# A change to a kernel

A Trainium2 kernel in raw Bass. Each change is traced through the code before it is run; then its result is given, and at the end why.

## The inputs

From the reference program:

~~~python
D_MODEL = 1024
BATCH = 1
SEQ = 512
DEPTH = 2
EPS = 1e-6
ROPE_THETA = 10000.0
NEG = -1e30
TINY = 1e-30
Q_BLOCK = 128
NSA_HEADS = 8
NSA_KV_GROUPS = 2
NSA_HEAD_DIM = 64
CMP_BLOCK = 32
CMP_STRIDE = 16
CMP_HIDDEN = 4 * NSA_HEAD_DIM
SLC_BLOCK = 64
SLC_TOPK = 16
N_LOCAL_FORCED = 2
FORCE_BONUS = 1e4
SLC_Q_BLOCK = 64
WINDOW = 512
MLA_HEADS = 8
MLA_Q_LORA = 256
MLA_KV_LORA = 128
MLA_NOPE = 64
MLA_ROPE = 32
MLA_V = 64
D_FF = 4 * D_MODEL
NSA_Q_COLS = NSA_HEADS * NSA_HEAD_DIM
NSA_KV_COLS = 2 * NSA_KV_GROUPS * NSA_HEAD_DIM
NSA_GATE_COLS = 3 * NSA_HEADS
IN_SPLITS = (NSA_Q_COLS, NSA_KV_COLS, NSA_KV_COLS, NSA_KV_COLS, NSA_GATE_COLS,
             MLA_Q_LORA, MLA_KV_LORA, MLA_ROPE, D_MODEL, D_MODEL)
IN_COLS = sum(IN_SPLITS)
kernel_name = 'hybrid_nsa_mla_gated_block'
_gather_bg = jax.vmap(jax.vmap(lambda t, i: t[i]))
_drawn_inputs = setup_inputs
def setup_inputs(seed: int = 0) -> dict:
    key = jax.random.key(seed)
    ks = jax.random.split(key, 20)
    L = DEPTH
    hd = NSA_HEAD_DIM
    def nrm(k, shape, scale):
        return jax.random.normal(k, shape, jnp.float32) * scale
    def gain(k, shape):
        return 1.0 + nrm(k, shape, 0.02)
    return {
        'x': nrm(ks[0], (BATCH, SEQ, D_MODEL), 1.0),
        'attn_norm': gain(ks[1], (L, D_MODEL)),
        'w_in': nrm(ks[2], (L, D_MODEL, IN_COLS), D_MODEL ** -0.5),
        'cmp_pe': nrm(ks[3], (L, 2, CMP_BLOCK, hd), 0.1),
        'cmp_w1': nrm(ks[4], (L, 2, CMP_BLOCK * hd, CMP_HIDDEN), (CMP_BLOCK * hd) ** -0.5),
        'cmp_w2': nrm(ks[5], (L, 2, CMP_HIDDEN, hd), CMP_HIDDEN ** -0.5),
        'nsa_w_o': nrm(ks[6], (L, NSA_Q_COLS, D_MODEL), NSA_Q_COLS ** -0.5),
        'mla_q_norm': gain(ks[7], (L, MLA_Q_LORA)),
        'mla_kv_norm': gain(ks[8], (L, MLA_KV_LORA)),
        'mla_w_uq': nrm(ks[9], (L, MLA_Q_LORA, MLA_HEADS * (MLA_NOPE + MLA_ROPE)), MLA_Q_LORA ** -0.5),
        'mla_w_ukv': nrm(ks[10], (L, MLA_KV_LORA, MLA_HEADS * (MLA_NOPE + MLA_V)), MLA_KV_LORA ** -0.5),
        'mla_w_o': nrm(ks[11], (L, MLA_HEADS * MLA_V, D_MODEL), (MLA_HEADS * MLA_V) ** -0.5),
        'w_out': nrm(ks[12], (L, D_MODEL, D_MODEL), D_MODEL ** -0.5),
        'mlp_norm': gain(ks[13], (L, D_MODEL)),
        'w_up': nrm(ks[14], (L, D_MODEL, D_FF), D_MODEL ** -0.5),
        'w_down': nrm(ks[15], (L, D_FF, D_MODEL), D_FF ** -0.5),
        'final_norm': gain(ks[16], (D_MODEL,)),
    }
def setup_inputs(seed=0):
    import zlib
    import numpy as np
    out = dict(_drawn_inputs(seed))
    spreads = {}
    factors = {'attn_norm': 8.0,
     'cmp_pe': 2.711,
     'mla_q_norm': 8.0,
     'mla_kv_norm': 8.0,
     'final_norm': 2.846}
    for name, (base, spread) in spreads.items():
        noise = np.random.default_rng([zlib.crc32(name.encode()), seed]).standard_normal(out[name].shape)
        drawn = base * np.exp(spread * noise) if base else spread * noise
        out[name] = jnp.asarray(drawn.astype(out[name].dtype))
    for name, factor in factors.items():
        out[name] = (out[name] * factor).astype(out[name].dtype)
    return out
~~~

## The kernel

This version passes the check below. Parts that the changes do not touch are left out, as marked.

~~~python
from contextlib import ExitStack
import concourse.bass as bass
from concourse import mybir
F32 = mybir.dt.float32
R32 = mybir.dt.float32r
BF16 = mybir.dt.bfloat16
ACT = mybir.ActivationFunctionType
ALU = mybir.AluOpType
AX = mybir.AxisListType
P = 128
L = 2
S = 512
# ... lines 13 to 24 left out
PREFIX = [("Q", 0), ("GATE", 0), ("Q", 1), ("GATE", 1), ("Q", 2), ("GATE", 2), ("Q", 3), ("GATE", 3), ("KS", 0), ("GATE", 4),
          ("KW", 0), ("GATE", 5), ("KC", 0), ("GATE", 6), ("VC", 0), ("GATE", 7), ("V", 0), ("W1", 0), ("V", 1), ("W1", 1),
          ("MISC", 0), ("W1", 2), ("CQ", 0), ("W1", 3), ("CQ", 1), ("W1", 4), ("CQ", 2), ("W1", 5), ("GATE", 8),
          ("W1", 6), ("GATE", 9), ("W1", 7), ("GATE", 10), ("W2K", 0), ("GATE", 11), ("W2V", 0), ("GATE", 12),
          ("GATE", 13), ("GATE", 14), ("GATE", 15)]
UNIT = {item: u for u, item in enumerate(PREFIX)}
U_MLA = len(PREFIX)
U_WO = U_MLA + PAIRS
U_OUT = U_WO + KT
U_MLP = U_OUT + KT
QUARTERS = 4
U_QUARTER = 2 * KT
NU = U_MLP + QUARTERS * U_QUARTER
TILE = {item: g for g, item in enumerate(p for p in PREFIX if p[0] in ("Q", "GATE", "KS", "KW", "KC", "VC", "MISC", "CQ"))}
G_MLA = len(TILE)
G_OUT = G_MLA + 4 * PAIRS
G_MLP = G_OUT + KT
# ... lines 42 to 47 stand in the diff
NSA_JOBS = [(t, e, br, qt) for t in range(PAIRS) for e in range(2) for br in range(2) for qt in reversed(range(QT))]
MLA_JOBS = [(t, e, 0, qt) for t in range(PAIRS) for e in range(2) for qt in reversed(range(QT))]
JOBS = NSA_JOBS + MLA_JOBS
NJ, NSA_NJ = len(JOBS), len(NSA_JOBS)
NSA_PASSES = NSA_NJ // QT
NHP = NJ // QT
PT_STEP = 384
PT_LEN = 3 * PT_STEP + S
LAG_SUM, LAG_T, LAG_SPLIT, LAG_PV, LAG_O = 1, 3, 4, 6, 7
STEPS = NJ + LAG_O
FR = 4
QK_STEP = {NSA_NJ // 2 + 10: 0, NSA_NJ + 3: 1, NSA_NJ + 11: 2, NSA_NJ + 19: 3}
V_STEP = {NSA_NJ // 2 + 14: 0, NSA_NJ + 9: 1, NSA_NJ + 17: 2, NSA_NJ + 25: 3}
QK_AFTER = [NSA_NJ // 2, NSA_NJ, NSA_NJ + 8, NSA_NJ + 16]
# ... lines 62 to 66 left out
class Chain:
    def __init__(self, eng, sem):
        self.eng, self.sem, self.n = eng, sem, 0
    def restart(self):
        self.eng.sem_clear(self.sem)
        self.n = 0
    def mark(self, ins):
        ins.then_inc(self.sem, 1)
        self.n += 1
    def wait(self):
        self.eng.wait_ge(self.sem, self.n)
def build(nc, units, params, x_in, tables, cf32, cmasks, gates_dram, out):
    ctx = ExitStack()
    with ctx:
# ... lines 81 to 84 left out
        def sem(name):
            return ctx.enter_context(nc.semaphore(name))
        x = sb("x", [P, KT, S], F32)
        stage = sb("stage", [P, 2, 1024], F32)
        wsplit = sb("wsplit", [P, 2, 2, 1024], R32)
# ... lines 90 to 92 left out
        pcT = sb("pcT", [P, 2, 2, S], R32)
        cn = sb("cn", [P, 2, 3, S], R32)
        vblk = sb("vblk", [P, 2, 4, P], R32)
        F = sb("F", [P, 8, S], F32)
# ... lines 97 to 101 left out
        constb = sb("constb", [P, 3, P], BF16)
        ones = sb("ones", [P, P], F32)
        par_all = sb("par_all", [P, L * NPAR + KT], F32)
# ... lines 105 to 110 left out
        sums = sb("sums", [P, 4], F32)
        rsum = sb("rsum", [P, 4], F32)
# ... lines 113 to 117 left out
        MV = [pcT[:, 0, :, :], area[:, 8192:9216].rearrange("p (c n) -> p c n", c=2)]
# ... lines 119 to 121 left out
        HK = area_b[:, 4096:4352].rearrange("p (c j n) -> p c j n", c=2, j=2)
        kcmp = area_b[:, S + PT_STEP:S + PT_STEP + 4 * NC].rearrange("p (c n) -> p c n", c=2)
        HV = area_b[:, 4352:5376].rearrange("p (c j g n) -> p c j g n", c=2, j=2, g=2)
        ident, mask01 = constf[:, 0, :], constf[:, 1, :].rearrange("p (q n) -> p q n", q=QT)
        identb, causal = constb[:, 0, :], constb[:, 1, :]
        cmask = constb[:, 2, :].rearrange("p (q n) -> p q n", q=QT)
        cosN, sinN, tabM = rope[:, 0, :], rope[:, 1, :], rope[:, 2, :]
        G = [bank("G0"), bank("G1")]
        SB = [bank("S0"), bank("S1")]
        TP = [bank("T0"), bank("T1")]
        O = [bank("O0"), bank("O1")]
        def sems(*names):
            return [sem(n) for n in names]
# ... lines 135 to 140 stand in the diff
                return t[:, 0:qt + 1, qt * P:(qt + 1) * P]
            t = PT[:, slot, c, P:P + QT * PT_STEP].rearrange("p (k n) -> p k n", n=PT_STEP)
            return t[:, 0:QT, 2 * P:3 * P]
        def tp_view(i, qt):
            return TP[i][:, 0:(qt + 1) * P].rearrange("p (k n) -> p k n", n=P)
        def output_of(j):
            t, e, br, qt = JOBS[j]
            if j < NSA_NJ:
                return t, (e, br, qt) == (1, 1, 0), slice(0, P), slice(0, P), t
            return PAIRS + 2 * t + e, qt == 0, slice(0, HD), slice(HD * e, HD * e + HD), PAIRS + t
# ... lines 151 to 156 stand in the diff
        s_gfree = sem("s_gfree")
        s_par = sem("s_par")
        s_sq, s_sqadd = sems("s_sq", "s_sqadd")
        s_ms, s_rms, s_rs = sems("s_ms", "s_rms", "s_rs")
        s_xhi, s_xlo = sems("s_xhi", "s_xlo")
        s_rot, s_roped = sems("s_rot", "s_roped")
        s_rhi, s_rlo, s_kl = sems("s_rhi", "s_rlo", "s_kl")
        s_vz, s_vhi, s_vlo = sems("s_vz", "s_vhi", "s_vlo")
        s_cc, s_tb, s_tbhi, s_tblo = sems("s_cc", "s_tb", "s_tbhi", "s_tblo")
        s_tgT, s_tg, s_gt = sems("s_tgT", "s_tg", "s_gt")
        s_pe1, s_swap, s_kpe = sems("s_pe1", "s_swap", "s_kpe")
        s_csq, s_csum, s_cms, s_crms = sems("s_csq", "s_csum", "s_cms", "s_crms")
        s_cf, s_chi, s_clo = sems("s_cf", "s_chi", "s_clo")
        s_ty = sem("s_ty")
        s_gst = sem("s_gst")
        s_gld = sems("s_gld0", "s_gld1")
        s_ht, s_hs, s_hT, s_hThi, s_hTlo = sems("s_ht", "s_hs", "s_hT", "s_hThi", "s_hTlo")
        s_kchi, s_kclo = sems("s_kchi", "s_kclo")
        s_cs, s_cmax, s_cexp, s_cw = sems("s_cs", "s_cmax", "s_cexp", "s_cw")
        s_cT, s_cThi, s_cTlo = sems("s_cT", "s_cThi", "s_cTlo")
        s_scores, s_max, s_exp, s_rsum, s_scl = sems("s_scores", "s_max", "s_exp", "s_rsum", "s_scl")
        s_trans, s_phi, s_plo = sems("s_trans", "s_phi", "s_plo")
        s_pv = sem("s_pv")
        s_ohi, s_olo = sems("s_ohi", "s_olo")
        s_mready, s_mhi, s_mlo = sems("s_mready", "s_mhi", "s_mlo")
        s_mab, s_mg, s_mghi, s_mglo = sems("s_mab", "s_mg", "s_mghi", "s_mglo")
        s_hsq, s_hhi, s_hlo = sems("s_hsq", "s_hhi", "s_hlo")
        s_fin, s_out = sems("s_fin", "s_out")
        s_stand = sem("s_stand")
        s_carry = sem("s_carry")
        s_dvec = sem("s_dvec")
        block = ctx.enter_context(nc.Block())
        @block.sync
        def _(sp):
            sp.dma_start(stage[:, 0, :], units[0]).then_inc(s_w[0], 16)
            sp.dma_start(stage[:, 1, :], units[1]).then_inc(s_w[1], 16)
            with sp.Fori(1, L * NU // 2 + 1) as i:
                for s in range(2):
                    sp.wait_ge(s_wlo, i * 2 + (s - 1))
                    sp.dma_start(stage[:, s, :], units[bass.ds(i * 2 + s, 1)].rearrange("o p n -> (o p) n"))\
                        .then_inc(s_w[s], 16)
            for m in range(KT):
                sp.wait_ge(s_fin, m + 1)
                sp.dma_start(out[m], final[m]).then_inc(s_out, 16)
            sp.wait_ge(s_w[0], 16 * (L * NU // 2 + 1))
            sp.wait_ge(s_w[1], 16 * (L * NU // 2 + 1))
# ... lines 203 to 216 stand in the diff
                for c in range(2):
                    for br in range(2):
                        zeros = VN[:, c, br, :, :].rearrange("p t (z n) -> p t z n", n=HD)
                        ins = pool.memset(zeros[:, :, 0:5:2, :].bitcast(F32), 0.0)
                ins.then_inc(s_vz, 1)
                for item in PREFIX:
                    if item in ROPED:
                        r = ROPED.index(item)
                        pool.wait_ge(s_gfree, l * NG + (TILE[item] + 1 + GFREE0))
                        if r >= 2:
                            pool.wait_ge(s_roped, l * 7 + (r - 1))
                        if r == 0:
                            pool.wait_ge(s_vz, l + 1)
# ... lines 230 to 236 left out
                    if item[0] == "GATE":
                        i = item[1]
# ... lines 239 to 241 left out
                    if item in (("GATE", 4), ("GATE", 5)):
                        r = item[1]
                        pool.wait_ge(s_rot, l * 7 + (r + 1))
                        pool.wait_ge(s_rhi, l * 6 + (r + 1))
                        for gr in range(2):
                            src = F[64 * gr:64 * gr + 64, 3 + r % 2, :]
                            for half in range(2):
                                ins = pool.tensor_tensor(KN[64 * half:64 * half + 64, r - 4, gr, 1, :], src,
                                                         KN[64 * gr:64 * gr + 64, r - 4, gr, 0, :], ALU.subtract)
                        ins.then_inc(s_kl, 1)
                pool.wait_ge(s_rot, l * 7 + 7)
                for j, (t, e, br, qt) in enumerate(JOBS):
                    pool.wait_ge(s_rsum, l * NJ + (j + 1))
# ... lines 255 to 257 left out
                    pool.tensor_scalar(p, p, rsum[:, j % 4:j % 4 + 1], gt[:, qt, col:col + 1] if gated else None,
                                       ALU.mult, ALU.mult if gated else ALU.bypass).then_inc(s_scl, 1)
                pool.wait_ge(s_gst, (l + 1) * (16 * NGATE))
                for m in range(KT):
                    if m < 2:
                        pool.wait_ge(s_plo, l * NJ + NJ)
                    else:
                        pool.wait_ge(s_mab, l * KT + (m - 1))
                    pool.sem_inc(s_stand, 1)
                    pool.dma_start(F[:, m % 2, :], gates_dram[m]).then_inc(s_gld[m % 2], 16)
                    pool.dma_start(F[:, 2 + m % 2, :], gates_dram[KT + m]).then_inc(s_gld[m % 2], 16)
                with pool.Fori(0, QUARTERS) as f:
                    for m in range(KT):
                        pool.wait_ge(s_gfree, l * NG + f * U_QUARTER + (G_MLP + m + 1 + GFREE0))
                        if m >= 2:
                            pool.wait_ge(s_hlo, l * (QUARTERS * KT) + f * KT + (m - 1))
                        pool.tensor_tensor(F[:, m % 2, :], Y[:, m % 2, :], Y[:, m % 2, :], ALU.mult)\
                            .then_inc(s_hsq, 1)
        @block.scalar
        def _(act):
# ... lines 278 to 285 stand in the diff
                    act.wait_ge(s_sqadd, n * KT + (m - 1))
                act.activation(F[:, m % 2, :], x[:, m, :], ACT.Square).then_inc(s_sq, 1)
                act.activation(xg[:, 0, m, :], x[:, m, :], ACT.Copy, scale=gain).then_inc(s_xhi, 1)
            def root(n, columns):
                act.wait_ge(s_ms, n + 1)
                if columns:
                    act.activation(rc[:, 2, :], TP[0][:, 0:QT], ACT.Sqrt, scale=1.0 / D, bias=eps)
                act.activation(F[:, 3, :], SB[0][:, :], ACT.Sqrt, scale=1.0 / D, bias=eps).then_inc(s_rms, 1)
            def jobs(l):
                for i in range(STEPS):
                    if i in QK_STEP:
                        mla_begin(l, QK_STEP[i])
                    if i - 2 in QK_STEP:
                        mla_q(l, QK_STEP[i - 2])
# ... lines 300 to 304 left out
                    if 0 <= j < NJ:
                        hp, qt = j // QT, JOBS[j][3]
                        act.wait_ge(s_trans, l * NJ + (j + 1))
                        if hp >= 2:
                            act.wait_ge(s_pv, l * NHP + (hp - 1))
                        act.activation(pt_view(hp % 2, 0, qt), tp_view(j % 2, qt), ACT.Copy).then_inc(s_phi, 1)
                    if i < NJ:
                        w = (JOBS[i][3] + 1) * P
                        act.wait_ge(s_max, l * NJ + (i + 1))
                        act.activation(prob(i, w), SB[i % 2][:, 0:w], ACT.Exp, bias=nmx[:, i % 4:i % 4 + 1],
                                       accum_out=sums[:, i % 4:i % 4 + 1]).then_inc(s_exp, 1)
                    j = i - LAG_O
                    if j >= 0:
                        n, last, src, dst, tile = output_of(j)
                        if last:
                            act.wait_ge(s_pv, l * NHP + (j // QT + 1))
                            act.activation(xg[dst, 0, tile, :], O[n % 2][src, :], ACT.Copy).then_inc(s_ohi, 1)
            def mla_begin(l, p):
                s = p % 2
                split_hi(l * (NU // 2), U_MLA + p + 1)
                act.wait_ge(s_scores, l * NJ + QK_AFTER[p])
                if p < 2:
                    for e in range(2):
                        ins = act.activation(MK[64:128, s, e, 0, :], kpe[64:128, :], ACT.Copy)
                    ins.then_inc(s_mhi, 1)
            def mla_q(l, p):
                for e in range(2):
                    act.wait_ge(s_gfree, l * NG + (G_MLA + 4 * p + e + 1 + GFREE0))
                    act.activation(MQ[:, p % 2, e, 0, :], Y[:, e, :], ACT.Copy, scale=MLA_SCALE).then_inc(s_mhi, 1)
            def mla_k(l, p):
                act.wait_ge(s_mready, l * 12 + (3 * p + 3))
                for e in range(2):
                    ins = act.activation(MK[0:64, p % 2, e, 0, :], G[0][64 * e:64 * e + 64, :], ACT.Copy)
                ins.then_inc(s_mhi, 1)
            def mla_v(l, p):
                act.wait_ge(s_pv, l * NHP + V_AFTER[p])
                act.wait_ge(s_wused, l * NU + (U_MLA + p + 1 + WUSED0))
                act.activation(MV[p % 2][:, 0, :], G[1][:, :], ACT.Copy).then_inc(s_mhi, 1)
# ... lines 343 to 352 stand in the diff
                def ahead(u):
                    split_hi(half, u + 1)
                def q_hi(r):
                    act.wait_ge(s_roped, l * 7 + (r + 1))
                    q = F[:, 3 + r % 2, :]
                    act.activation(QS[0:64, 2 * r, :], q[0:64], ACT.Copy, scale=NSA_SCALE)
                    act.activation(QS[64:128, 2 * r + 1, :], q[64:128], ACT.Copy, scale=NSA_SCALE).then_inc(s_rhi, 1)
                def k_hi(br):
                    act.wait_ge(s_roped, l * 7 + (5 + br))
                    for gr in range(2):
                        k = F[64 * gr:64 * gr + 64, 3 + br, :]
                        for hf in range(2):
                            ins = act.activation(KN[64 * hf:64 * hf + 64, br, gr, 0, :], k, ACT.Copy)
                    ins.then_inc(s_rhi, 1)
                def v_hi():
                    act.wait_ge(s_rs, l * 2 + 1)
                    act.wait_ge(s_wused, l * NU + (UNIT["V", 1] + 1 + WUSED0))
                    for tt in range(QT):
                        src = SB[tt // 2][:, 256 * (tt % 2):256 * (tt % 2) + 256]
                        src = src.rearrange("p (b g n) -> p b g n", b=2, g=2)
                        for br in range(2):
                            dst = VN[:, 0, br, tt, :].rearrange("p (z n) -> p z n", n=HD)
                            ins = act.activation(dst[:, 1:4:2, :], src[:, br], ACT.Copy, scale=rc[:, 0, tt:tt + 1])
                    ins.then_inc(s_vhi, 1)
                def copies(kind):
# ... lines 378 to 384 left out
                    for gr in range(2):
                        act.activation(F[0:64, 5 + gr, :], src[64 * gr:64 * gr + 64, :], ACT.Copy)
                        ins = act.activation(F[64:128, 5 + gr, 0:S - 1], src[64 * gr:64 * gr + 64, 1:S], ACT.Copy)
                    ins.then_inc(s_cc, 1)
                def blocks_hi(kind):
                    act.wait_ge(s_tb, l * 2 + (kind + 1))
                    act.activation(TB[:, kind, 0, :, :].rearrange("p j n -> p (j n)"), tbf, ACT.Copy)\
# ... lines 392 to 396 left out
                def swap_key():
                    act.wait_ge(s_pe1, l + 1)
                    act.activation(F[64:96, 4, :], kpe[96:128, :], ACT.Copy)
                    act.activation(F[96:128, 4, :], kpe[64:96, :], ACT.Copy).then_inc(s_swap, 1)
# ... lines 401 to 409 left out
                def c_hi():
                    for c in range(3):
                        act.wait_ge(s_cf, l * 3 + (c + 1))
                        act.activation(cn[:, 0, c, :], F[:, c, :], ACT.Copy).then_inc(s_chi, 1)
                def hidden(kind):
                    act.wait_ge(s_wused, l * NU + (UNIT["W1", 4 * kind + 3] + 1 + WUSED0))
                    act.activation(F[0:64, 7, 256 * kind:256 * kind + 256], O[kind][0:64, 0:256], ACT.Tanh, scale=0.5)\
                        .then_inc(s_ht, 1)
                def hidden_hi(kind):
                    act.wait_ge(s_hT, l * 2 + (kind + 1))
                    hT = TP[kind][:, 0:128]
                    if kind == 0:
                        act.activation(HK[:, 0, :, :].rearrange("p j n -> p (j n)"), hT, ACT.Copy, scale=0.5)\
                            .then_inc(s_hThi, 1)
                    else:
                        dst = HV[:, 0, :, :, :].rearrange("p j g (r n) -> p (j g) r n", n=NC)
                        src = hT.rearrange("p (a n) -> p a n", n=NC).unsqueeze(2).broadcast_to([P, 4, 4, NC])
                        act.activation(dst, src, ACT.Copy, scale=0.5).then_inc(s_hThi, 1)
                def kc_hi():
                    act.wait_ge(s_wused, l * NU + (UNIT["W2K", 0] + 1 + WUSED0))
                    act.activation(kcmp[:, 0, :], SB[0][:, 0:64], ACT.Copy).then_inc(s_kchi, 1)
                def vc_hi():
                    act.wait_ge(s_wused, l * NU + (UNIT["W2V", 0] + 1 + WUSED0))
                    for gr in range(2):
                        for b in range(4):
                            dst = vblk[32 * b:32 * b + 32, 0, 2 * gr + b // 2, 64 * (b % 2):64 * (b % 2) + 64]
                            ins = act.activation(dst, SB[1][32 * b:32 * b + 32, 64 * gr:64 * gr + 64], ACT.Copy)
                    ins.then_inc(s_kchi, 1)
                def compressed_exp():
                    for i in range(2):
                        act.wait_ge(s_cmax, l * 2 + (i + 1))
# ... lines 441 to 448 stand in the diff
                    if (name, i) == ("V", 0):
                        copies(1)
                    if (name, i) == ("MISC", 0):
                        v_hi()
                        blocks_hi(1)
                    if (name, i) == ("CQ", 1):
                        hidden(0)
                        nsa_gates()
                        swap_key()
                    if (name, i) == ("CQ", 2):
                        hidden_hi(0)
                    if (name, i) == ("W1", 5):
                        c_squares()
# ... lines 462 to 481 left out
                for gr in range(2):
                    act.wait_ge(s_cT, l * 2 + (gr + 1))
                    act.activation(pcT[:, gr, 0, :], TP[gr][:, :], ACT.Copy).then_inc(s_cThi, 1)
                jobs(l)
                for m in range(KT):
                    ahead(U_WO + m)
                    act.wait_ge(s_mg, l * KT + (m + 1))
                    act.activation(H[:, 0, m, :], F[:, 6 + m % 2, :], ACT.Copy, scale=0.5).then_inc(s_mghi, 1)
                for m in range(KT):
                    ahead(U_OUT + m)
                    square(l * 2 + 1, m, l * NG + (G_OUT + m + 1 + GFREE0), par[:, PR_MLP + m:PR_MLP + m + 1])
                def up(f):
                    for m in range(KT):
                        split_hi(l * (NU // 2) + f * KT, U_MLP + m + 1)
# ... lines 496 to 498 left out
                        act.activation(H[:, 0, m, :], Y[:, m % 2, :], ACT.Square).then_inc(s_hhi, 1)
                up(0)
                with act.Fori(0, QUARTERS - 1) as f:
                    for m in range(KT):
                        split_hi(l * (NU // 2) + f * KT, U_MLP + KT + m + 1)
                    up(f + 1)
                for m in range(KT):
                    split_hi(l * (NU // 2) + (QUARTERS - 1) * KT, U_MLP + KT + m + 1)
                    square(l * 2 + 2, m, (l + 1) * NG + (GFREE0 - KT + m + 1), nextgain[:, m:m + 1])
            root(L * 2, False)
        @block.vector
        def _(dve):
            chain = Chain(dve, s_dvec)
# ... lines 512 to 518 stand in the diff
            def norm_sum(n, m, gain):
                dve.wait_ge(s_sq, n * KT + (m + 1))
                if m == 0:
                    dve.tensor_copy(F[:, 2, :], F[:, 0, :]).then_inc(s_sqadd, 1)
                else:
                    dve.wait_ge(s_sqadd, n * KT + m)
                    dve.tensor_tensor(F[:, 2, :], F[:, 2, :], F[:, m % 2, :], ALU.add).then_inc(s_sqadd, 1)
                dve.wait_ge(s_xhi, n * KT + (m + 1))
                rest(xg[:, 1, m, :], x[:, m, :], gain, xg[:, 0, m, :]).then_inc(s_xlo, 1)
            def norm_end(n, columns):
                dve.wait_ge(s_rms, n + 1)
                if columns:
                    chain.mark(dve.reciprocal(rc[:, 0, :], rc[:, 2, :]))
# ... lines 532 to 538 stand in the diff
                    if i in QK_STEP:
                        mla_begin(l, QK_STEP[i])
                    if i - 1 in QK_STEP:
                        mla_rotate(l, QK_STEP[i - 1])
                    if i - 2 in QK_STEP:
                        mla_q(l, QK_STEP[i - 2])
                    if i - 4 in QK_STEP:
# ... lines 546 to 560 stand in the diff
                        dve.wait_ge(s_phi, l * NJ + (j + 1))
                        dve.tensor_tensor(pt_view(slot, 1, qt), tp_view(j % 2, qt), pt_view(slot, 0, qt), ALU.subtract)\
                            .then_inc(s_plo, 1)
                    j = i - LAG_O
                    if j >= 0:
                        n, last, src, dst, tile = output_of(j)
                        if last:
                            dve.wait_ge(s_ohi, l * NOUT + (n + 1))
                            dve.tensor_tensor(xg[dst, 1, tile, :], O[n % 2][src, :], xg[dst, 0, tile, :], ALU.subtract)\
                                .then_inc(s_olo, 1)
            def mla_begin(l, p):
                s = p % 2
                split_lo(l * (NU // 2), U_MLA + p + 1)
                if p < 2:
                    dve.wait_ge(s_mhi, l * NMHI + (MHI0[p] + 1))
                    for e in range(2):
                        ins = dve.tensor_tensor(MK[64:128, s, e, 1, :], kpe[64:128, :], MK[64:128, s, e, 0, :],
                                                ALU.subtract)
# ... lines 579 to 582 left out
                    dve.tensor_tensor(Y[:, e, :], G[e][:, :], tabM, ALU.mult).then_inc(s_gfree, 1)
            def mla_q(l, p):
                for e in range(2):
                    dve.wait_ge(s_mhi, l * NMHI + (MHI0[p] + (1 if p < 2 else 0) + e + 1))
                    rest(MQ[:, p % 2, e, 1, :], Y[:, e, :], MLA_SCALE, MQ[:, p % 2, e, 0, :]).then_inc(s_mlo, 1)
            def mla_k(l, p):
                s = p % 2
                dve.wait_ge(s_mhi, l * NMHI + (MHI0[p] + (1 if p < 2 else 0) + 3))
                for e in range(2):
                    ins = dve.tensor_tensor(MK[0:64, s, e, 1, :], G[0][64 * e:64 * e + 64, :], MK[0:64, s, e, 0, :],
                                            ALU.subtract)
                ins.then_inc(s_gfree, 1)
            def mla_v(l, p):
                dve.wait_ge(s_mhi, l * NMHI + (MHI0[p] + (5 if p < 2 else 4)))
# ... lines 597 to 607 stand in the diff
                    split_lo(half, u + 1)
                def evac(item, dst):
                    dve.wait_ge(s_wused, l * NU + (UNIT[item] + 1 + WUSED0))
                    dve.tensor_tensor(dst, G[TILE[item] % 2][:, :], rs[:, :], ALU.mult).then_inc(s_gfree, 1)
                def own(item):
                    dve.wait_ge(s_gfree, l * NG + (TILE[item] + 1 + GFREE0))
                def q_lo(r):
                    dve.wait_ge(s_rhi, l * 6 + (r + 1))
                    q = F[:, 3 + r % 2, :]
                    rest(QS[64:128, 2 * r, :], q[0:64], NSA_SCALE, QS[0:64, 2 * r, :])
                    rest(QS[0:64, 2 * r + 1, :], q[64:128], NSA_SCALE, QS[64:128, 2 * r + 1, :]).then_inc(s_rlo, 1)
                def rotated(r):
                    dve.wait_ge(s_rot, l * 7 + (r + 1))
# ... lines 621 to 647 left out
                def blocks_lo(kind):
                    dve.wait_ge(s_tbhi, l * 2 + (kind + 1))
                    dve.tensor_tensor(TB[:, kind, 1, :, :].rearrange("p j n -> p (j n)"), tbf,
                                      TB[:, kind, 0, :, :].rearrange("p j n -> p (j n)"), ALU.subtract)\
# ... lines 652 to 669 left out
                def c_lo():
                    for c in range(3):
                        dve.wait_ge(s_chi, l * 3 + (c + 1))
                        dve.tensor_tensor(cn[:, 1, c, :], F[:, c, :], cn[:, 0, c, :], ALU.subtract).then_inc(s_clo, 1)
# ... lines 674 to 689 left out
                def kc_lo():
                    dve.wait_ge(s_kchi, l * 2 + 1)
                    dve.tensor_tensor(kcmp[:, 1, :], SB[0][:, 0:64], kcmp[:, 0, :], ALU.subtract).then_inc(s_kclo, 1)
                def vc_lo():
                    dve.wait_ge(s_kchi, l * 2 + 2)
                    for gr in range(2):
                        for b in range(4):
                            rows, cols = slice(32 * b, 32 * b + 32), slice(64 * (b % 2), 64 * (b % 2) + 64)
                            ins = dve.tensor_tensor(vblk[rows, 1, 2 * gr + b // 2, cols],
                                                    SB[1][rows, 64 * gr:64 * gr + 64],
                                                    vblk[rows, 0, 2 * gr + b // 2, cols], ALU.subtract)
# ... lines 701 to 709 left out
                def compressed_weights():
                    dve.wait_ge(s_gt, l + 1)
                    for i in range(2):
# ... lines 713 to 721 left out
                        chain.mark(dve.tensor_scalar(tot, tot, TINY, None, ALU.max))
                        chain.wait()
                        chain.mark(dve.reciprocal(tot, tot))
                        chain.wait()
                        chain.mark(dve.tensor_tensor(tot.rearrange("p (q h) -> p q h", q=2),
                                                     tot.rearrange("p (q h) -> p q h", q=2),
                                                     gt[:, 2 * i:2 * i + 2, 0:HEADS], ALU.mult))
                        chain.wait()
                        dve.tensor_tensor(e3, e3, tot.unsqueeze(2).broadcast_to([P, 16, NC]), ALU.mult).then_inc(s_cw, 1)
                chain.restart()
                dve.wait_ge(s_xlo, l * 16 + 8)
                dve.tensor_copy(nextgain[:, :], par_all[:, bass.ds(l * NPAR + NPAR, KT)])
                dve.tensor_copy(par[:, :], par_all[:, bass.ds(l * NPAR, NPAR)]).then_inc(s_par, 1)
# ... lines 735 to 741 stand in the diff
                        r = ROPED.index(item)
                        evac(item, Y[:, 0, :])
                        own(item)
                        chain.mark(dve.tensor_tensor(F[:, 2, :], Y[:, 0, :], cosN, ALU.mult))
                        if 1 <= r <= 4:
                            q_lo(r - 1)
                    if name == "GATE":
                        if i == 8:
                            dve.wait_ge(s_csq, l * 3 + 2)
                            dve.tensor_tensor(F[:, 3, :], F[:, 3, :], F[:, 4, :], ALU.add).then_inc(s_csum, 1)
                        if i == 10:
                            hidden(1)
                        if i == 11:
# ... lines 755 to 766 left out
                        evac(item, Y[:, 1, :])
# ... lines 768 to 773 left out
                        if 9 <= i <= 12:
                            dve.wait_ge(s_crms, l + 1)
                            piece = F[:, 3 if i < 11 else 6, S // 2 * (1 - i % 2):S // 2 * (2 - i % 2)]
                            chain.mark(dve.reciprocal(piece, piece))
                        if i == 13:
                            c_norm()
                    if name == "VC":
                        evac(item, Y[:, 0, :])
                    if item == ("V", 1):
                        blocks(1)
                    if name == "MISC":
                        v_lo()
                        blocks_lo(1)
                        evac(item, Y[:, 0, :])
                        key_products()
                    if name == "CQ":
# ... lines 790 to 793 left out
                        evac(item, F[:, i, :])
# ... lines 795 to 797 left out
                for gr in range(2):
                    dve.wait_ge(s_cThi, l * 2 + (gr + 1))
                    dve.tensor_tensor(pcT[:, gr, 1, :], TP[gr][:, :], pcT[:, gr, 0, :], ALU.subtract).then_inc(s_cTlo, 1)
# ... lines 801 to 805 left out
                for m in range(KT):
                    ahead(U_WO + m)
                    dve.wait_ge(s_wused, l * NU + (U_WO + m + 1 + WUSED0))
# ... lines 809 to 818 left out
                for m in range(KT):
                    ahead(U_OUT + m)
                    dve.wait_ge(s_wused, l * NU + (U_OUT + m + 1 + WUSED0))
                    dve.tensor_tensor(x[:, m, :], x[:, m, :], G[(G_OUT + m) % 2][:, :], ALU.add).then_inc(s_gfree, 1)
                    norm_sum(l * 2 + 1, m, par[:, PR_MLP + m:PR_MLP + m + 1])
                def up(f):
                    for m in range(KT):
                        split_lo(l * (NU // 2) + f * KT, U_MLP + m + 1)
                        if isinstance(f, int) and m == 0:
                            norm_end(l * 2 + 1, False)
                        dve.wait_ge(s_wused, l * NU + f * U_QUARTER + (U_MLP + m + 1 + WUSED0))
# ... lines 830 to 833 left out
                        dve.tensor_tensor(H[:, 1, m, :], F[:, m % 2, :], H[:, 0, m, :], ALU.subtract).then_inc(s_hlo, 1)
                def down(f, k):
                    split_lo(l * (NU // 2) + f * KT, U_MLP + KT + k + 1)
                    dve.wait_ge(s_wused, l * NU + f * U_QUARTER + (U_MLP + KT + k + 1 + WUSED0))
# ... lines 838 to 841 left out
                        down(f, k)
                    up(f + 1)
                for k in range(KT):
                    down(QUARTERS - 1, k)
                    norm_sum(l * 2 + 2, k, nextgain[:, k:k + 1])
            norm_end(L * 2, False)
            for m in range(KT):
                dve.scalar_tensor_tensor(final[m], x[:, m, :], par_all[:, L * NPAR + m:L * NPAR + m + 1], rs[:, :],
                                         ALU.mult, ALU.mult).then_inc(s_fin, 1)
        @block.tensor
        def _(pe):
            def three(dst, a, b, first, last, check=False):
                pe.matmul(dst, a(0), b(0), start=first, stop=False, skip_group_check=check)
# ... lines 855 to 861 stand in the diff
                for k in range(KT):
                    if first is not None:
                        first(k)
                    ins = three(dst, wtile(u, k), rows(t, k), k == 0, k == KT - 1)
                ins.then_inc(s_wused, 1)
            def mean_square(n, columns):
                pe.wait_ge(s_sqadd, n * KT + KT)
                if columns:
                    for tt in range(QT):
# ... lines 871 to 878 stand in the diff
                def free(g):
                    pe.wait_ge(s_gfree, l * NG + (g + 1 + GFREE0 - 2))
                def project(g, u, first=None):
                    unit(u)
                    free(g)
                    tile(G[g % 2][:, :], u, xg, first)
                def values_of(hf):
                    unit(UNIT["V", hf])
                    for tt in range(QT):
                        dst = SB[tt // 2][:, 256 * (tt % 2):256 * (tt % 2) + 256]
                        for k in range(4):
                            ins = three(dst, lambda c: xg[:, c, 4 * hf + k, tt * P:(tt + 1) * P],
                                        wtile(UNIT["V", hf], k, 256),
                                        hf == 0 and k == 0 and tt % 2 == 0, hf == 1 and k == 3, True)
                    ins.then_inc(s_wused, 1)
# ... lines 894 to 912 left out
                def hidden(i):
# ... lines 914 to 916 left out
                    unit(UNIT["W1", i])
                    for c in range(4):
                        j = 4 * (i % 4) + c
                        ins = three(O[kind][0:64, 0:256], lambda b: TB[:, kind, b, j, :], wtile(UNIT["W1", i], c, 256),
                                    j == 0, j == 15)
                    ins.then_inc(s_wused, 1)
                def compressed_keys():
                    unit(UNIT["W2K", 0])
                    pe.wait_ge(s_hTlo, l * 2 + 1)
                    pe.wait_ge(s_crms, l + 1)
                    for c in range(2):
                        ins = three(SB[0][:, 0:64], wtile(UNIT["W2K", 0], c), lambda b: HK[:, b, c, :], c == 0, c == 1)
                    ins.then_inc(s_wused, 1)
                def compressed_values():
                    unit(UNIT["W2V", 0])
                    pe.wait_ge(s_hTlo, l * 2 + 2)
                    for gr in range(2):
                        for c in range(2):
                            ins = three(SB[1][:, 64 * gr:64 * gr + 64], lambda b: HV[:, b, c, gr, :],
                                        wtile(UNIT["W2V", 0], c, 64), c == 0, c == 1)
                    ins.then_inc(s_wused, 1)
# ... lines 938 to 956 left out
                            cols = (qt % 2) * 256 + gr * P
                            ins = pe.transpose(TP[gr][:, qt * P:(qt + 1) * P], F[:, 6 + qt // 2, cols:cols + P], ident)
                        ins.then_inc(s_cT, 1)
                for item in PREFIX:
                    name, i = item
                    if name == "V":
                        values_of(i)
                    elif name == "W1":
                        hidden(i)
                    elif name == "W2K":
                        compressed_keys()
                    elif name == "W2V":
                        compressed_values()
                    else:
# ... lines 971 to 976 stand in the diff
                    if item == ("CQ", 1):
                        hidden_T(0)
                    if item == ("GATE", 8):
                        c_mean_squares()
                    if item == ("GATE", 10):
                        hidden_T(1)
                    if item == ("GATE", 12):
                        compressed_scores()
                weights_T()
                def scores(i):
                    t, e, br, qt = JOBS[i]
                    w = (qt + 1) * P
                    dst = SB[i % 2]
                    if i >= 2:
                        pe.wait_ge(s_exp, l * NJ + (i - 1))
# ... lines 992 to 1002 left out
                def turn(j):
                    pe.wait_ge(s_scl, l * NJ + (j + 1))
                    if j >= 2:
                        pe.wait_ge(s_plo, l * NJ + (j - 1))
# ... lines 1007 to 1009 left out
                def values(j):
# ... lines 1011 to 1014 left out
                    pe.wait_ge(s_plo, l * NJ + (j + 1))
# ... lines 1016 to 1020 left out
                    if opens and nsa:
                        three(dst[:, :], lambda c: vblk[:, c, t, :], lambda c: pcT[:, t // 2, c, :], True, False)
# ... lines 1023 to 1034 left out
                def mla_q(p):
                    u, g = U_MLA + p, G_MLA + 4 * p
# ... lines 1037 to 1042 left out
                def mla_k(p):
                    free(G_MLA + 4 * p + 2)
                    three(G[0][:, :], wtile(U_MLA + p, 4), rows(cn, 2), True, True).then_inc(s_mready, 1)
                def mla_v(p):
                    u, g = U_MLA + p, G_MLA + 4 * p
# ... lines 1048 to 1051 left out
                    ins.then_inc(s_wused, 1)
# ... lines 1053 to 1057 left out
                for i in range(STEPS):
# ... lines 1059 to 1064 left out
                    if i < NJ:
                        scores(i)
                    if i >= LAG_PV and i - LAG_PV < NJ:
                        values(i - LAG_PV)
                    if 0 <= i - LAG_T < NJ:
                        turn(i - LAG_T)
                pe.wait_ge(s_olo, l * NOUT + NOUT)
                for m in range(KT):
# ... lines 1073 to 1078 left out
                    ins.then_inc(s_wused, 1)
# ... lines 1080 to 1110 left out
def _units(w):
# ... lines 1112 to 1114 left out
    for l in range(L):
# ... lines 1116 to 1134 left out
        for kind in range(2):
            slab = _columns(w1[kind], r(256))
            for i in range(4):
                put(UNIT["W1", 4 * kind + i], slab[:, 1024 * i:1024 * i + 1024])
        put(UNIT["W2K", 0], _columns(w2[0], np.concatenate([r(64), r(64)])))
        put(UNIT["W2V", 0], _columns(w2[1], r(64)))
        for p in range(PAIRS):
# ... lines 1142 to 1144 left out
            put(U_MLA + p, np.concatenate([uq, _columns(w["mla_w_ukv"][l], np.concatenate(kv))], axis=1))
# ... lines 1146 to 1181 left out
def kernel(**inputs):
# ... lines 1183 to 1188 left out
    arrays = {
        "units": _units(w), "params": _params(w), "tables": tables, "cf32": cf, "cmasks": cb,
        "x_in": np.ascontiguousarray(w["x"][0].T.reshape(KT, P, S).transpose(1, 0, 2)),
# ... lines 1192 to 1196 left out
    build(nc, ins["units"], ins["params"], ins["x_in"], ins["tables"], ins["cf32"], ins["cmasks"], gates, out)
    r = run(nc, [arrays], core_ids=[0])
    return np.ascontiguousarray(r.results[0]["out"].reshape(D, S).T).reshape(1, S, D)
~~~

## The check

Each version is built for the chip and then run in the instruction-level simulator with its race detector on. The run must end, and the outputs must be finite and agree with the reference within bounds. A version can fail by a data race, a semaphore race, a deadlock, NaN or inf, wrong values, a read of memory that it has not written, or a refusal by the build. The simulator fills memory that was never written with NaN and refuses most reads of bytes that still belong to an earlier tile. The race detector takes semaphore waits and drains, with what follows from them, as order. Queue order serves between TensorE's matmuls and transposes, except in the row-tile case below; on another engine it does not order a compute instruction's write after an earlier compute instruction's read, whatever the distance. It also counts as data races, when nothing orders them, two engines on one PSUM bank and 32-partition quadrant, reads included; two matmuls from different row tiles of one tiling mode into one bank and quadrant; and two Pool instructions in which different Q7 cores both read or both write the same 16 partitions, the cores being counted from each operand's start partition. A wait on an engine's compute instruction covers its earlier compute instructions. Most reads of SBUF or PSUM bytes last written under another tensor's name are refused, padding included.

## Change 1, to the kernel above

~~~diff
--- before.py
+++ after.py
@@ -42,6 +42,9 @@
 NG = G_MLP + QUARTERS * U_QUARTER
 ROPED = [("Q", 0), ("Q", 1), ("Q", 2), ("Q", 3), ("KS", 0), ("KW", 0), ("KC", 0)]
 NGATE = 2 * KT
+BIG = [u for u, item in enumerate(PREFIX) if item[0] not in ("W1", "W2K", "W2V")]
+SLOT = {u: BIG.index(u) % 2 if u in BIG else 2 for u in range(U_MLA)}
+PREV = {u: max([v for v in range(-2, u) if SLOT.get(v, v % 2) == SLOT[u]], default=-1) for u in range(U_MLA)}
 WUSED0 = 2
 GFREE0 = KT + 2
 PR_ATTN, PR_MLP, PR_QN, PR_KVN, PR_PE, NPAR = 0, 8, 16, 18, 19, 51
@@ -135,6 +138,13 @@
         eps = small[:, 0, 16:17]
         tbf = F[:, 0:2, :].rearrange("p a n -> p (a n)")
         final = [F[:, 4, :], F[:, 5, :], F[:, 6, :], F[:, 7, :], F[:, 0, :], F[:, 1, :], Y[:, 0, :], Y[:, 1, :]]
+        wslots = [wsplit[:, 0], wsplit[:, 1], pcT[:, :, :, :].rearrange("p g c n -> p g (c n)")]
+        def wslot(u):
+            return wslots[SLOT.get(u, u % 2)]
+        def splits(u):
+            if u not in BIG:
+                return []
+            return [u + 1] if u + 1 not in SLOT or u + 1 in BIG else [u + 1, u + 2]
         def pt_view(slot, c, qt):
             if qt < 3:
                 t = PT[:, slot, c, 0:QT * PT_STEP].rearrange("p (k n) -> p k n", n=PT_STEP)
@@ -151,6 +161,8 @@
         def prob(j, w):
             return F[:, j % FR, 0:w]
         s_const, s_init = sems("s_const", "s_init")
+        s_params = sem("s_params")
+        s_x = sems("s_x0", "s_x1", "s_x2", "s_x3")
         s_w = sems("s_w0", "s_w1")
         s_whi, s_wlo = sems("s_whi", "s_wlo")
         s_wused = sem("s_wused")
@@ -203,14 +215,13 @@
             sp.wait_ge(s_out, 16 * KT)
         @block.gpsimd
         def _(pool):
-            pool.dma_start(x[:, :, :], x_in).then_inc(s_const, 16)
-            pool.dma_start(par_all[:, :], params).then_inc(s_const, 16)
+            pool.dma_start(par_all[:, :], params).then_inc(s_params, 16)
             pool.dma_start(rope[:, :, :], tables).then_inc(s_const, 16)
             pool.dma_start(constf[:, :, :], cf32).then_inc(s_const, 16)
             pool.dma_start(F[:, 4, 0:3 * P].rearrange("p (c n) -> p c n", c=3), cmasks).then_inc(s_const, 16)
             pool.memset(ones[:, :], 1.0).then_inc(s_init, 1)
             pool.memset(vblk[:, :, :, :].bitcast(F32), 0.0).then_inc(s_init, 1)
-            pool.wait_ge(s_const, 80)
+            pool.wait_ge(s_const, 64)
             with pool.Fori(0, L) as l:
                 pool.wait_ge(s_par, l + 1)
                 pool.sem_inc(s_stand, 1)
@@ -278,8 +289,8 @@
             def split_hi(half, u):
                 s = u % 2
                 act.wait_ge(s_w[s], half * 16 + (u // 2 + 1) * 16)
-                act.wait_ge(s_wused, half * 2 + (u + 1))
-                act.activation(wsplit[:, s, 0, :], stage[:, s, :], ACT.Copy).then_inc(s_whi, 1)
+                act.wait_ge(s_wused, half * 2 + (PREV.get(u, u - 2) + 1 + WUSED0))
+                act.activation(wslot(u)[:, 0, :], stage[:, s, :], ACT.Copy).then_inc(s_whi, 1)
             def square(n, m, x_ready, gain):
                 act.wait_ge(s_gfree, x_ready)
                 if m >= 2:
@@ -343,10 +354,12 @@
             def gate_tanh(l, i):
                 act.wait_ge(s_gfree, l * NG + (TILE["GATE", i] + 1 + GFREE0))
                 act.activation(Y[:, 1, :], Y[:, 1, :], ACT.Tanh, scale=0.5).then_inc(s_ty, 1)
-            act.wait_ge(s_const, 80)
-            act.wait_ge(s_init, 4)
+            for i in range(4):
+                act.dma_start(x[:, 2 * i:2 * i + 2, :], x_in[:, 2 * i:2 * i + 2, :]).then_inc(s_x[i], 16)
+            act.wait_ge(s_params, 16)
             split_hi(0, 0)
             for m in range(KT):
+                act.wait_ge(s_x[m // 2], 16)
                 square(0, m, GFREE0 - KT + (m + 1), par_all[:, PR_ATTN + m:PR_ATTN + m + 1])
             with act.Fori(0, L) as l:
                 half = l * (NU // 2)
@@ -441,8 +454,10 @@
                         act.activation(F[:, 6 + i, :], F[:, 4 + i, :], ACT.Exp).then_inc(s_cexp, 1)
                 act.wait_ge(s_par, l + 1)
                 for u, (name, i) in enumerate(PREFIX):
-                    ahead(u)
+                    for v in splits(u):
+                        split_hi(half, v)
                     if u == 0:
+                        act.wait_ge(s_init, 4)
                         root(l * 2, True)
                     if (name, i) == ("GATE", 7):
                         blocks_hi(0)
@@ -512,7 +527,7 @@
             def split_lo(half, u):
                 s = u % 2
                 dve.wait_ge(s_whi, half * 2 + (u + 1))
-                dve.tensor_tensor(wsplit[:, s, 1, :], stage[:, s, :], wsplit[:, s, 0, :], ALU.subtract)\
+                dve.tensor_tensor(wslot(u)[:, 1, :], stage[:, s, :], wslot(u)[:, 0, :], ALU.subtract)\
                     .then_inc(s_wlo, 1)
             def rest(out_ap, full, scale, hi):
                 return dve.scalar_tensor_tensor(out_ap, full, scale, hi, ALU.mult, ALU.subtract)
@@ -532,7 +547,7 @@
                     chain.wait()
                     dve.tensor_scalar(rc[:, 1, :], rc[:, 0, :], 0.5, None, ALU.mult)
                 dve.reciprocal(rs[:, :], F[:, 3, :]).then_inc(s_rs, 1)
-                dve.wait_ge(s_const, 80)
+                dve.wait_ge(s_const, 64)
                 dve.wait_ge(s_rs, n + 1)
             def jobs(l):
                 for i in range(STEPS):
@@ -546,15 +561,15 @@
                         mla_k(l, QK_STEP[i - 4])
                     if i in V_STEP:
                         mla_v(l, V_STEP[i])
-                    j = i - LAG_SUM
-                    if 0 <= j < NJ:
-                        dve.wait_ge(s_exp, l * NJ + (j + 1))
-                        dve.reciprocal(rsum[:, j % 4:j % 4 + 1], sums[:, j % 4:j % 4 + 1]).then_inc(s_rsum, 1)
                     if i < NJ:
                         w = (JOBS[i][3] + 1) * P
                         dve.wait_ge(s_scores, l * NJ + (i + 1))
                         dve.tensor_reduce(nmx[:, i % 4:i % 4 + 1], SB[i % 2][:, 0:w], AX.X, ALU.max, negate=True)\
                             .then_inc(s_max, 1)
+                    j = i - LAG_SUM
+                    if 0 <= j < NJ:
+                        dve.wait_ge(s_exp, l * NJ + (j + 1))
+                        dve.reciprocal(rsum[:, j % 4:j % 4 + 1], sums[:, j % 4:j % 4 + 1]).then_inc(s_rsum, 1)
                     j = i - LAG_SPLIT
                     if 0 <= j < NJ:
                         slot, qt = (j // QT) % 2, JOBS[j][3]
@@ -597,11 +612,12 @@
                 dve.tensor_tensor(MV[p % 2][:, 1, :], G[1][:, :], MV[p % 2][:, 0, :], ALU.subtract).then_inc(s_gfree, 1)
             dve.sem_inc(s_gfree, GFREE0)
             dve.memset(eps, EPS).then_inc(s_init, 1)
-            dve.wait_ge(s_const, 80)
-            dve.tensor_copy(constb[:, :, :].rearrange("p c n -> p (c n)"), F[:, 4, 0:3 * P]).then_inc(s_init, 1)
+            dve.wait_ge(s_params, 16)
             split_lo(0, 0)
             for m in range(KT):
                 norm_sum(0, m, par_all[:, PR_ATTN + m:PR_ATTN + m + 1])
+            dve.wait_ge(s_const, 64)
+            dve.tensor_copy(constb[:, :, :].rearrange("p c n -> p (c n)"), F[:, 4, 0:3 * P]).then_inc(s_init, 1)
             with dve.Fori(0, L) as l:
                 half = l * (NU // 2)
                 def ahead(u):
@@ -735,7 +751,8 @@
                 dve.wait_ge(s_par, l + 1)
                 for u, item in enumerate(PREFIX):
                     name, i = item
-                    ahead(u)
+                    for v in splits(u):
+                        split_lo(half, v)
                     if u == 0:
                         norm_end(l * 2, True)
                     if item in ROPED:
@@ -855,7 +872,7 @@
                 pe.matmul(dst, a(0), b(1), start=False, stop=False, skip_group_check=check)
                 return pe.matmul(dst, a(1), b(0), start=False, stop=last, skip_group_check=check)
             def wtile(u, k, width=P):
-                return lambda c: wsplit[:, u % 2, c, k * width:(k + 1) * width]
+                return lambda c: wslot(u)[:, c, k * width:(k + 1) * width]
             def rows(t, k):
                 return lambda c: t[:, c, k, :]
             def tile(dst, u, t, first=None):
@@ -871,8 +888,6 @@
                         pe.matmul(TP[0][:, tt:tt + 1], F[:, 2, tt * P:(tt + 1) * P], ones[:, 0:1], start=True, stop=True)
                 pe.matmul(SB[0][:, :], ones[:, :], F[:, 2, :], start=True, stop=True).then_inc(s_ms, 1)
             pe.sem_inc(s_wused, WUSED0)
-            pe.wait_ge(s_init, 4)
-            pe.wait_ge(s_const, 80)
             with pe.Fori(0, L) as l:
                 def unit(u):
                     pe.wait_ge(s_wlo, l * NU + (u + 1))
@@ -971,6 +986,8 @@
                         project(TILE[item], UNIT[item],
                                 (lambda k: pe.wait_ge(s_xlo, l * 16 + (k + 1))) if item == ("Q", 0) else None)
                     if item == ("Q", 0):
+                        pe.wait_ge(s_init, 4)
+                        pe.wait_ge(s_const, 64)
                         mean_square(l * 2, True)
                     if item == ("CQ", 0):
                         gates_T()
~~~

### Trace

1. The hunks, in order.
 - Hunk 1 adds the tables `BIG`, `SLOT` and `PREV` over the PREFIX units.
 - Hunk 2 adds `wslots`, whose third entry is a view of `pcT`, together with `wslot` and `splits`.
 - Hunk 3 adds the semaphores `s_params` and `s_x0..3`.
 - Hunk 4 (Pool) drops the `x` DMA, moves the `par_all` DMA to `s_params`, and changes `s_const, 80` to `s_const, 64`.
 - Hunk 5 makes `split_hi` use `PREV` and `wslot`.
 - Hunk 6 (Act prologue) adds four `x` DMAs and waits on `s_params` and `s_x`; the `s_const` and `s_init` waits go.
 - Hunk 7 loops over `splits(u)` on Act and waits `s_init, 4` at u == 0.
 - Hunk 8 makes `split_lo` use `wslot`.
 - Hunk 9 puts 64 in the `s_const` wait of `norm_end`.
 - Hunk 10 swaps the max and the reciprocal in the DVE `jobs`.
 - Hunk 11 (DVE prologue) waits `s_params`, then moves the `s_const` wait, now 64, and the `constb` copy after `norm_sum`.
 - Hunk 12 loops over `splits` on DVE.
 - Hunk 13 makes `wtile` use `wslot`.
 - Hunks 14 and 15 move the PE waits on `s_init` and `s_const` behind `Q 0`, with 64.

2. Tables. PREFIX numbers Q0 = 0 up to V0 = 16, W1 0 = 17, V1 = 18, W1 1 = 19, MISC = 20, and so on to W2V = 35, GATE12..15 = 36..39, with U_MLA = 40. `BIG` is 0..16, the even numbers 18..34, then 36..39, which is 30 units. Slots: 16→0, 18→1, 20→0, 34→1, 36→0, 39→1; units 17, 19, ..., 35 take slot 2. Unit 40 takes 40 % 2 = 0, and unit 39 has 1, so parity resumes correctly. `PREV[0]` = -2, `PREV[17]` = -1, `PREV[18]` = 15, `PREV[19]` = 17, `PREV[20]` = 16. For u ≥ 40 the default u - 2 gives u + 1, the former wait value. Unit 124 of one layer is written as U_MLP + 16 = 76, slot 0, and read as unit 0 in slot 0. The tables close.

3. Does `splits` visit every unit once and in order? u = 0..15 give [u+1]; 16 gives [17, 18]; 17 gives []; 18 gives [19, 20]; 34 gives [35, 36]; 35 gives []; 36 gives [37]; 39 gives [40], since 40 is not in SLOT. The order stays sequential, so the counts in `s_whi` and `s_wlo` keep their meaning.

4. Could the second split of a pair block? At u = 18, unit 19 waits `s_wused` for 17 + 3 = 20, the same count at the same place as before. Unit 20 waits 16 + 3 = 19, which is smaller. Its stage load waits `s_wlo` for unit 18, which DVE finished at u = 16. DVE runs the same pair at the same u. No cycle arises here.

5. `pcT` as a weight slot. Hi is `pcT[:, 0]` and lo is `pcT[:, 1]`, each 1024 wide and R32, legal for matmul operands as `wsplit` was. Does a later writer overrun a weight still being read? Act writes `pcT[:, gr, 0, :]` after `act.wait_ge(s_cT, ...)`, and `weights_T()` comes after W2V in PE order. A wait on an engine's compute instruction covers its earlier compute instructions, so unit 35 has been read. In layer 1, unit 17 waits `s_wused` for NU + 2, which means every unit of layer 0; PE had then finished with `MV[0]` and the compressed weights. The printed readers of `pcT` are all on PE. The name of the tensor does not change either. This closes.

6. Hunk 6: `x` chunks 2i and 2i+1 carry `s_x[i]`, and `act.wait_ge(s_x[m // 2], 16)` stands before `square(0, m, ...)`. DVE reads `x[:, m, :]` in `rest` only after `s_xhi`, which Act raises after that wait. `par_all` is read by Act and DVE after `s_params` reaches 16, its one DMA. The Trainium skill's DMA page says only the full 16 means landed; each of these semaphores has one DMA. `square` waits `s_gfree` for 3 + m, at most 10, and DVE raises it by GFREE0 = 10 first. This closes.

7. Does `F[:, 4]` survive until the moved `constb` copy? The prologue `square` and `norm_sum` use F rows 0, 1 and 2 only. `root` writes row 3, and it follows `act.wait_ge(s_init, 4)`. So nothing overwrites row 4.

8. Count of `s_const`. Before the change five DMAs carried it: `x`, `par_all`, `rope`, `constf` and the `cmasks` load, so 5 * 16 = 80, equal to the old waits. After hunk 4 `x` goes to `s_x` and `par_all` to `s_params`. The remaining increments are
 `pool.dma_start(rope[:, :, :], tables).then_inc(s_const, 16)`,
 `pool.dma_start(constf[:, :, :], cf32).then_inc(s_const, 16)` and
 `pool.dma_start(F[:, 4, 0:3 * P]...cmasks).then_inc(s_const, 16)`.
 That is 48. Two DMAs left and the wait dropped by one only. Could a left-out line supply a fourth? In the passing code 80 was met exactly by the five printed DMAs, and both the SP prologue and the Pool prologue are printed whole. An extra increment before would have let a wait for 80 pass with a DMA still outstanding. The diff adds no other one. So `s_const` stops at 48.

9. What blocks. Pool stops at `pool.wait_ge(s_const, 64)` ahead of its loop. DVE finishes `split_lo(0, 0)` and eight `norm_sum` trips, then stops at `dve.wait_ge(s_const, 64)`. The `constb` copy, fourth increment of `s_init` after the two Pool memsets and `eps`, never runs, so `s_init` stays at 3. Act enters layer 0. It waits first at `act.wait_ge(s_par, l + 1)`, which DVE raises inside its own loop, so it stops there. PE waits `s_wlo` for 1 and the `s_xlo` counts, all met, runs the `Q 0` projection, and stops at `pe.wait_ge(s_init, 4)`. No engine can proceed.

10. Does anything fail before that? The prologue accesses were ordered in steps 6 and 7. PE's `Q 0` tile writes G[0], which nobody else has touched, after `free(0)` with `s_gfree` at 10, wait 9. Its weights are unit 0 in slot 0, behind `s_wlo`. The operands `xg` lie behind `s_xlo`. No race or unwritten read shows on the executed part.

11. Hunk 10. With the max first, scores i waits `s_exp` for i - 1, which Act raises from the max of job i - 2; the reciprocal of j = i - 1 then follows. The max writes column i % 4 and the reciprocal reads column j % 4 of another tensor. No circular wait comes from the swap, and the program does not reach it.

12. Weighing. The slot tables, the `pcT` reuse and the split order hold. The `s_const` total of 48 against waits for 64 is certain on every schedule and is met in the prologue. The forecast is a hang, with DVE and Pool waiting for an increment that no instruction makes.

Verdict before the run: it deadlocks (chance of passing: 3 in 100).

### Result

The version deadlocked.

~~~text
DeadlockException: Deadlock detected!
simulate(): machine quiescent with 6 timeline(s) still parked — deadlock:
  The program has branches, so an instruction said to be still to come may never run.
  Core 0: PL is stuck at I-108 (RegisterMove, just after kernel.py:223): s_const (Sem100) is 48 and must be >= 64. Everything found on this core that adds to it has run; PL I-103 (DMACopy, kernel.py:221) is the last in program order.
  Core 0: DVE is stuck at I-2861 (TensorCopy, kernel.py:620): s_const (Sem100) is 48 and must be >= 64. Everything found on this core that adds to it has run; PL I-103 (DMACopy, kernel.py:221) is the last in program order.
  Core 0: SP is stuck at I-9628 (FusedRegOps, just before kernel.py:208): s_wlo (Sem110) is 1 and must be >= 2. DVE I-2897 (TensorTensor, kernel.py:530) would add 1, but comes 12 instructions after I-2861, where DVE is stuck; 91 more instructions would add to it.
  Core 0: PE is stuck at I-5150 (EventSemaphore, just before kernel.py:888): s_init (Sem101) is 3 and must be >= 4. DVE I-2861 (TensorCopy, kernel.py:620) would add 1, but DVE is stuck at it.
  Core 0: ACT is stuck at I-9640 (FusedRegOps, just before kernel.py:293): s_par (Sem113) is 0 and must be >= 1. DVE I-2882 (TensorCopy, kernel.py:750) would add 1, but comes 9 instructions after I-2861, where DVE is stuck.
~~~

## Trying a fix

Step 8 found it: s_const ends at 48 because three DMAs still raise it, the last being PL I-103. PL I-108 and DVE I-2861 need 64. The SP, PE and ACT parks follow from DVE's, as in step 9. All four waits need 48.

~~~diff
--- before.py
+++ after.py
@@ -222,5 +222,5 @@
             pool.memset(ones[:, :], 1.0).then_inc(s_init, 1)
             pool.memset(vblk[:, :, :, :].bitcast(F32), 0.0).then_inc(s_init, 1)
-            pool.wait_ge(s_const, 64)
+            pool.wait_ge(s_const, 48)
             with pool.Fori(0, L) as l:
                 pool.wait_ge(s_par, l + 1)
@@ -548,5 +548,5 @@
                     dve.tensor_scalar(rc[:, 1, :], rc[:, 0, :], 0.5, None, ALU.mult)
                 dve.reciprocal(rs[:, :], F[:, 3, :]).then_inc(s_rs, 1)
-                dve.wait_ge(s_const, 64)
+                dve.wait_ge(s_const, 48)
                 dve.wait_ge(s_rs, n + 1)
             def jobs(l):
@@ -617,5 +617,5 @@
             for m in range(KT):
                 norm_sum(0, m, par_all[:, PR_ATTN + m:PR_ATTN + m + 1])
-            dve.wait_ge(s_const, 64)
+            dve.wait_ge(s_const, 48)
             dve.tensor_copy(constb[:, :, :].rearrange("p c n -> p (c n)"), F[:, 4, 0:3 * P]).then_inc(s_init, 1)
             with dve.Fori(0, L) as l:
@@ -988,5 +988,5 @@
                     if item == ("Q", 0):
                         pe.wait_ge(s_init, 4)
-                        pe.wait_ge(s_const, 64)
+                        pe.wait_ge(s_const, 48)
                         mean_square(l * 2, True)
                     if item == ("CQ", 0):
~~~

A count of 48 is the full total of rope, constf and cmasks, so each wait still covers all three loads and can now be met. The constb copy then brings s_init to 4 and frees Act and PE. The main risk is a second fault behind the hang: the pcT weight slot, the paired splits or the swapped max and reciprocal. Their waits close on the printed lines, so a pass is likely. Chance of passing: 88 in 100.

The patched version passed the check.

The run confirms that all four waits at 48 let the program end with correct outputs; no wait was tested alone, and the patched version was not run on a chip. The patch cures the fault and gives up nothing of the change. Two slips in the try. "The SP, PE and ACT parks follow from DVE's, as in step 9" holds for PE and ACT, but step 9 does not treat SP, parked on `s_wlo`. The try also says that `s_init` at 4 "frees Act and PE"; that holds for PE, but Act was parked on `s_par`, which DVE raises once it is in its loop, and needs `s_init` only after that.

## Why change 1 failed

The deciding rule comes from the code and the message: a wait must not exceed what the increments can reach. Before the change five loads met the waits for 80 exactly. The full total is also the right value, because the Trainium skill's DMA page says that only the full 16 of a load means its data landed.

A chip would hang too (not run): the debugging page lists an unsatisfiable semaphore wait as a cause of a hang.

The trace in hindsight. Step 8 decided it. The parking places that step 9 gives for Pool, DVE, ACT and PE agree with the message; it leaves out SP.

Step 5 is false where it says "The printed readers of `pcT` are all on PE". DVE reads it too: in the `subtract` that writes `pcT[:, gr, 1, :]`, in the one that writes `MV[p % 2][:, 1, :]` for `MV[0]`, and now in `split_lo` through `wslot`.

The patched version keeps the slot tables, the `pcT` reuse, the deferred `constb` copy and the DVE swap, and it passes; that settles those doubts for the simulator only. The fault rested on no left-out line.

To carry over. When DMAs are moved off a shared semaphore, add up the increments of those that remain (16 each here), and compare the total with every wait on that semaphore on every engine.
